# Token columns reordered so that each half holds eight meta tokens, with layer 1 on 256-wide halves and simplified layer-norm sums

A Trainium2 kernel in Tile, reviewed for correctness before it was run.

## The reference

~~~python
import math
import jax, jax.numpy as jnp
from jax import lax
import numpy as np
D_MODEL = 1024
BATCH = 1
SEQ = 512
DEPTH = 2
N_META = 16
N_A = DEPTH // 2
N_B = DEPTH - N_A
N_HEADS = 8
HEAD_DIM = D_MODEL // N_HEADS
D_FF = 2816
CONV_WIDTH = 3
BLOCK = 128
PAD = (-N_META) % BLOCK
LN_EPS = 1e-5
DEEPNORM_ALPHA = (2 * DEPTH) ** 0.25
DEEPNORM_BETA = (8 * DEPTH) ** -0.25
NEG_INF = -1e30
kernel_name = "yoco_shortconv_fox_macaron_deepnorm"
def layer_norm(x, g, b):
    xf = x.astype(jnp.float32)
    mu = jnp.mean(xf, axis=-1, keepdims=True)
    var = jnp.mean(jnp.square(xf - mu), axis=-1, keepdims=True)
    y = (xf - mu) * lax.rsqrt(var + LN_EPS) * g.astype(jnp.float32) + b.astype(jnp.float32)
    return y.astype(x.dtype)
def swiglu(x, wg, wu, wd):
    return (jax.nn.silu(x @ wg) * (x @ wu)) @ wd
def short_conv(x, w_in, w_conv, w_out):
    bgate, cgate, val = jnp.split(x @ w_in, 3, axis=-1)
    u = cgate * val
    y = lax.conv_general_dilated(
        u, w_conv[:, None, :].astype(u.dtype),
        window_strides=(1,), padding=[(CONV_WIDTH - 1, 0)],
        dimension_numbers=("NWC", "WIO", "NWC"),
        feature_group_count=D_MODEL)
    return (bgate * y) @ w_out
def shared_kv(h, kv_w, f_bias):
    bsz, L, _ = h.shape
    kvf = h @ kv_w
    k = kvf[..., :D_MODEL].reshape(bsz, L, N_HEADS, HEAD_DIM)
    v = kvf[..., D_MODEL:2 * D_MODEL].reshape(bsz, L, N_HEADS, HEAD_DIM)
    f_logit = (kvf[..., 2 * D_MODEL:] + f_bias).astype(jnp.float32)
    log_f = jax.nn.log_sigmoid(f_logit)
    pad4 = ((0, 0), (PAD, 0), (0, 0), (0, 0))
    k = jnp.pad(k, pad4).transpose(0, 2, 1, 3)
    v = jnp.pad(v, pad4).transpose(0, 2, 1, 3)
    log_f = jnp.pad(log_f, ((0, 0), (PAD, 0), (0, 0)))
    c = jnp.cumsum(log_f, axis=1).transpose(0, 2, 1)
    return k, v, c
def forgetting_attention(h, w_q, w_o, k, v, c):
    bsz, L, _ = h.shape
    Lp = L + PAD
    n_blocks = Lp // BLOCK
    scale = 1.0 / math.sqrt(HEAD_DIM)
    q = (h @ w_q).reshape(bsz, L, N_HEADS, HEAD_DIM)
    q = jnp.pad(q, ((0, 0), (PAD, 0), (0, 0), (0, 0))).transpose(0, 2, 1, 3)
    k_pos = jnp.arange(Lp)
    def one_block(i):
        start = i * BLOCK
        qb = lax.dynamic_slice_in_dim(q, start, BLOCK, axis=2)
        cq = lax.dynamic_slice_in_dim(c, start, BLOCK, axis=2)
        s = jnp.einsum("bhqd,bhkd->bhqk", qb, k).astype(jnp.float32) * scale
        s = s + cq[..., :, None] - c[..., None, :]
        q_pos = start + jnp.arange(BLOCK)
        mask = (k_pos[None, :] <= q_pos[:, None]) & (k_pos[None, :] >= PAD)
        s = jnp.where(mask, s, NEG_INF)
        p = jax.nn.softmax(s, axis=-1)
        return jnp.einsum("bhqk,bhkd->bhqd", p.astype(v.dtype), v)
    o = lax.map(one_block, jnp.arange(n_blocks))
    o = o.transpose(1, 0, 3, 2, 4).reshape(bsz, Lp, D_MODEL)[:, PAD:]
    return o @ w_o
def setup_inputs(seed: int = 0) -> dict:
    key = jax.random.key(seed)
    ks = jax.random.split(key, 20)
    f32 = jnp.float32
    def nrm(k, shape, scale):
        return jax.random.normal(k, shape, f32) * scale
    d_s = D_MODEL ** -0.5
    f_s = D_FF ** -0.5
    x = nrm(ks[0], (BATCH, SEQ, D_MODEL), 1.0)
    meta = nrm(ks[1], (N_META, D_MODEL), 1.0)
    ffn1_wg = nrm(ks[2], (DEPTH, D_MODEL, D_FF), d_s)
    ffn1_wu = nrm(ks[3], (DEPTH, D_MODEL, D_FF), d_s)
    ffn1_wd = nrm(ks[4], (DEPTH, D_FF, D_MODEL), f_s * DEEPNORM_BETA)
    ffn2_wg = nrm(ks[5], (DEPTH, D_MODEL, D_FF), d_s)
    ffn2_wu = nrm(ks[6], (DEPTH, D_MODEL, D_FF), d_s)
    ffn2_wd = nrm(ks[7], (DEPTH, D_FF, D_MODEL), f_s * DEEPNORM_BETA)
    ln_gain = 1.0 + nrm(ks[8], (DEPTH, 3, D_MODEL), 0.02)
    ln_bias = nrm(ks[9], (DEPTH, 3, D_MODEL), 0.02)
    conv_w_in = nrm(ks[10], (N_A, D_MODEL, 3 * D_MODEL), d_s)
    conv_w = nrm(ks[11], (N_A, CONV_WIDTH, D_MODEL), CONV_WIDTH ** -0.5)
    conv_w_out = nrm(ks[12], (N_A, D_MODEL, D_MODEL), d_s * DEEPNORM_BETA)
    w_k = nrm(ks[13], (D_MODEL, D_MODEL), d_s)
    w_v = nrm(ks[14], (D_MODEL, D_MODEL), d_s * DEEPNORM_BETA)
    w_f = nrm(ks[15], (D_MODEL, N_HEADS), d_s * 0.5)
    kv_w = jnp.concatenate([w_k, w_v, w_f], axis=1)
    f_bias = 3.0 + nrm(ks[16], (N_HEADS,), 0.5)
    attn_w_q = nrm(ks[17], (N_B, D_MODEL, D_MODEL), d_s)
    attn_w_o = nrm(ks[18], (N_B, D_MODEL, D_MODEL), d_s * DEEPNORM_BETA)
    return {"x": x, "meta": meta,
            "ffn1_wg": ffn1_wg, "ffn1_wu": ffn1_wu, "ffn1_wd": ffn1_wd,
            "ffn2_wg": ffn2_wg, "ffn2_wu": ffn2_wu, "ffn2_wd": ffn2_wd,
            "ln_gain": ln_gain, "ln_bias": ln_bias,
            "conv_w_in": conv_w_in, "conv_w": conv_w, "conv_w_out": conv_w_out,
            "kv_w": kv_w, "f_bias": f_bias,
            "attn_w_q": attn_w_q, "attn_w_o": attn_w_o}
def reference(x, meta, ffn1_wg, ffn1_wu, ffn1_wd, ffn2_wg, ffn2_wu, ffn2_wd,
              ln_gain, ln_bias, conv_w_in, conv_w, conv_w_out, kv_w, f_bias,
              attn_w_q, attn_w_o):
    bsz = x.shape[0]
    h = jnp.concatenate(
        [jnp.broadcast_to(meta.astype(x.dtype)[None], (bsz, N_META, D_MODEL)), x], axis=1)
    k_sh = v_sh = c_sh = None
    for l in range(DEPTH):
        h = layer_norm(DEEPNORM_ALPHA * h + 0.5 * swiglu(h, ffn1_wg[l], ffn1_wu[l], ffn1_wd[l]),
                       ln_gain[l, 0], ln_bias[l, 0])
        if l < N_A:
            mix = short_conv(h, conv_w_in[l], conv_w[l], conv_w_out[l])
        else:
            j = l - N_A
            mix = forgetting_attention(h, attn_w_q[j], attn_w_o[j], k_sh, v_sh, c_sh)
        h = layer_norm(DEEPNORM_ALPHA * h + mix, ln_gain[l, 1], ln_bias[l, 1])
        h = layer_norm(DEEPNORM_ALPHA * h + 0.5 * swiglu(h, ffn2_wg[l], ffn2_wu[l], ffn2_wd[l]),
                       ln_gain[l, 2], ln_bias[l, 2])
        if l == N_A - 1:
            k_sh, v_sh, c_sh = shared_kv(h, kv_w, f_bias)
    return h[:, N_META:]
_drawn_inputs = setup_inputs
def setup_inputs(seed=0):
    import zlib
    import numpy as np
    out = dict(_drawn_inputs(seed))
    spreads = {}
    factors = {'meta': 10.935, 'f_bias': 26.624, 'attn_w_q': 2.986}
    for name, (base, spread) in spreads.items():
        noise = np.random.default_rng([zlib.crc32(name.encode()), seed]).standard_normal(out[name].shape)
        drawn = base * np.exp(spread * noise) if base else spread * noise
        out[name] = __import__('jax').numpy.asarray(drawn.astype(out[name].dtype))
    for name, factor in factors.items():
        out[name] = (out[name] * factor).astype(out[name].dtype)
    return out
~~~

## The kernel before

This version passed the check below.

Parts that the change does not touch are left out, as marked.

~~~python
import math
from contextlib import ExitStack, contextmanager
import concourse.bass as bass
import concourse.tile as tile
from concourse import mybir
from concourse.masks import make_identity
from concourse._compat import with_exitstack
F32 = mybir.dt.float32
F32R = mybir.dt.float32r
I32 = mybir.dt.int32
AF = mybir.ActivationFunctionType
ALU = mybir.AluOpType
AX = mybir.AxisListType
PSUM = bass.MemoryType.PSUM
DRAM = bass.MemoryType.DRAM
P = 128
D = 1024
KD = D // P
S = 512
M = 16
T = S + M
FF = 2816
NF = FF // P
H = 8
DEPTH = 2
ALPHA = (2 * DEPTH) ** 0.25
EPS = 1e-5
NEG = -1e30
QSCALE = 1.0 / math.sqrt(P)
CHUNKS = ((0, 4), (4, 6), (10, 6), (16, 6))
LEAD = 3
LAG = (8, 12)
SOON = 600
AHEAD = 3
SPAN = (((0, 264), (264, 264)), ((16, 256), (272, 256), (16, 512)))
HW = 264
KH = KD // 2
@with_exitstack
def trunk_kernel(
    ctx: ExitStack,
    tc: tile.TileContext,
    x, meta,
    ffn1_wg, ffn1_wu, ffn1_wd, ffn2_wg, ffn2_wu, ffn2_wd,
    ln_gain, ln_bias, conv_w_in, conv_w, conv_w_out, kv_w, f_bias,
    attn_w_q, attn_w_o, out,
):
    nc = tc.nc
    cpool = ctx.enter_context(tc.tile_pool(name="cpool", bufs=1))
    act = ctx.enter_context(tc.tile_pool(name="act", bufs=1))
    xp = ctx.enter_context(tc.tile_pool(name="xp", bufs=14))
    hid = ctx.enter_context(tc.tile_pool(name="hid", bufs=12))
    rawp = ctx.enter_context(tc.tile_pool(name="rawp", bufs=3))
    wp = ctx.enter_context(tc.tile_pool(name="wp", bufs=5))
    gup = ctx.enter_context(tc.tile_pool(name="gup", bufs=8))
    nrm = ctx.enter_context(tc.tile_pool(name="nrm", bufs=1))
    tiny = ctx.enter_context(tc.tile_pool(name="tiny", bufs=2))
    dram = ctx.enter_context(tc.tile_pool(name="dram", bufs=1, space=DRAM))
    psp = ctx.enter_context(tc.tile_pool(name="psp", bufs=8, space=PSUM))
    def psum(name):
        return psp.tile([P, 512], F32, tag="ps", name=name)
    def htile(name, dtype=F32R):
        return hid.tile([P, T], dtype, tag="h", name=name)
    def gtile(name, n=T, dtype=F32):
        return gup.tile([P, T + 2], dtype, tag="g", name=name)[:, :n]
    def xtile(name, dtype=F32R):
        return xp.tile([P, KH, HW], dtype, tag="x", name=name)
    ident = cpool.tile([P, P], F32, name="ident")
    make_identity(nc, ident)
    ones_pre = cpool.tile([P, P], F32R, name="ones_pre")
    nc.gpsimd.memset(ones_pre.bitcast(F32), 1.0 / P)
    ones_all = cpool.tile([P, P], F32, name="ones_all")
    nc.gpsimd.memset(ones_all, 1.0 / D)
    tri = cpool.tile([P, P], F32, name="tri")
    nc.gpsimd.memset(tri, 0.0)
    nc.gpsimd.affine_select(
        out=tri, in_=tri, compare_op=ALU.is_ge, fill=NEG, base=0,
        pattern=[[-1, P]], channel_multiplier=1,
    )
    vecs = cpool.tile([P, 120], F32, name="vecs")
    fbias = cpool.tile([H, 1], F32, name="fbias")
    cqT = cpool.tile([P, 4, H], F32, name="cqT")
    y = act.tile([P, KD, T], F32, name="y")
    k_dram = dram.tile([H, P, T], F32, name="k_dram")
    v_dram = dram.tile([H, P, 5 * P], F32, name="v_dram")
    c_dram = dram.tile([H, T], F32, name="c_dram")
    def cols(t, h, layer):
        o, w = SPAN[layer][h]
        return t[:, :, o:o + w]
    newest = []
    recent = []
    hidden = []
    @contextmanager
    def behind(*after):
        with ExitStack() as stack:
            for ins in after:
                stack.enter_context(tc.issue_after(ins.ins))
            yield
    def split_w(src, shape, home=None):
# ... lines 99 to 101 left out
        else:
            wh = wp.tile([P, KD * P], F32R, tag="wh", name="wh")
            wl = wp.tile([P, KD * P], F32R, tag="wl", name="wl")
# ... lines 105 to 108 left out
        recent[:] = [nc.scalar.copy(a, src)]
        with behind(*newest[-1:]):
            recent.append(nc.vector.tensor_tensor(b, src, a.bitcast(F32), ALU.subtract))
        return a, b
    class Weights:
        def __init__(self, w_ap, r0, kn, c0, n):
            self.a, self.r0, self.kn, self.c0, self.n = w_ap, r0, kn, c0, n
            self.raw, self.got, self.home = {}, {}, {}
        def load(self, m):
            g = m // 2
            if g not in self.raw:
                raw = rawp.tile([P, KD, 256], F32, tag="raw", name="raw")
# ... lines 121 to 139 left out
    class Quads:
        def __init__(self, aps, home=None):
            self.aps, self.raws, self.got, self.home = aps, {}, {}, home
        def load(self, half, apart=False):
            if half not in self.raws:
                raw = rawp.tile([P, KD, 256], F32, tag="raw", name="raw")
# ... lines 146 to 152 left out
            return self.raws[half]
        def part(self, m, half):
            return self.load(half)[:, :, :, m * P:(m + 1) * P]
        def sums(self):
# ... lines 157 to 159 left out
            s = wp.tile([P, KD * P], F32, tag="ws", bufs=1, name="s")
# ... lines 161 to 181 left out
    waiting = []
    def later(n, fn):
        waiting.append([n, fn])
    def tick():
        for entry in waiting:
# ... lines 187 to 191 left out
    def flush():
        while waiting:
            tick()
    def gemms(jobs, ks, start=True, stop=True, chained=False):
        for k in ks:
            for ps, (wh, wl), (rh, rl) in jobs:
# ... lines 198 to 210 left out
    class Plain:
        def __init__(self, layer, early):
            self.layer = layer
            self.q = {}
            self.early = early
            self.late = lambda: None
        def made(self, h, m):
# ... lines 218 to 224 left out
            return split_x(a[:, k:k + 2, :w], b[:, k:k + 2, :w], yv[:, m:m + 2, :])
        def operands(self, h):
            w = SPAN[self.layer][h][1]
            return tuple(
                (lambda k, i=i: self.q[k // KH, h][i][:, k % KH, :w]) for i in range(2))
    class Mixed:
        def __init__(self, layer, left=None):
            self.layer, self.left = layer, left
            self.w = SPAN[layer][0][1]
            self.q = {}
        def tiles(self, name, k):
# ... lines 236 to 241 left out
            return tuple(t[:, k:k + 2, :self.w] for t in self.q[name])
        def part(self, i, j, k):
            return cols(y, j, self.layer)[:, i * KH + k:i * KH + k + 2, :]
        def made(self, h, m):
            i, k = m // KH, m % KH
            return split_x(*self.tiles(f"b{i + 1}{h + 1}", k), self.part(i, h, k))
        def early(self):
            pass
        def late(self):
# ... lines 251 to 271 left out
        def fourth(self):
            for k, t in self.t.items():
                nc.vector.scalar_tensor_tensor(t, t, -1.0, self.part(1, 0, k), ALU.mult, ALU.subtract)
                split_x(*self.tiles("t4", k), t)
        def __getitem__(self, name):
            if name == "b12":
                return tuple(
                    (lambda k, t=t: self.q["b12", t, k - k % 2][:, k % 2, :]) for t in ("xh", "xl"))
            a, b = self.q[name]
            return (lambda k: a[:, k, :self.w]), (lambda k: b[:, k, :self.w])
    def rsqrt(v, r, a):
        nc.vector.tensor_scalar(
            r.bitcast(I32), v.bitcast(I32), -0.5, 1597463007.0, ALU.mult, ALU.add)
        nc.vector.tensor_tensor(a, r, r, ALU.mult)
        nc.vector.scalar_tensor_tensor(a, a, -0.1875, v, ALU.mult, ALU.mult)
        nc.vector.scalar_tensor_tensor(r, a, 0.5625, r, ALU.add, ALU.mult)
        nc.vector.scalar_tensor_tensor(a, r, 64.0 / 9, r, ALU.mult, ALU.mult)
        nc.vector.tensor_tensor(v, v, a, ALU.mult)
        nc.vector.scalar_tensor_tensor(a, v, -10.0 / 3, v, ALU.add, ALU.mult)
        return nc.vector.scalar_tensor_tensor(r, a, 5.0, r, ALU.add, ALU.mult)
    class Norm:
        def __init__(self, layer, i, eps, to):
            self.layer, self.i, self.eps, self.to = layer, i, eps, to
            self.s1, self.s2, self.sq, self.early, self.last = {}, {}, {}, {}, {}
            self.chain = []
        def tmp(self, h, tag, bufs=2):
            w = SPAN[self.layer][h][1]
            return nrm.tile([P, HW], F32, tag=tag, bufs=bufs, name=tag)[:, :w]
        def pre(self, h, scale):
            yv = cols(y, h, self.layer)
            w = yv.shape[2]
            first = nrm.tile([P, HW], F32R, tag="first", bufs=1, name="first")[:, :w]
            nc.scalar.copy(first, yv[:, 0, :])
            def shift():
                pc = psum("pc")[:, :w]
                nc.tensor.matmul(pc, lhsT=ones_pre, rhs=first, start=True, stop=True)
                if scale is None:
                    cb = pc.unsqueeze(1).broadcast_to([P, KD, w])
                    nc.vector.tensor_tensor(yv, yv, cb, ALU.subtract)
                else:
                    cb = pc.unsqueeze(1).broadcast_to([P, KD - 1, w])
                    nc.vector.tensor_tensor(yv[:, 0, :], yv[:, 0, :], pc, ALU.subtract)
                    nc.vector.scalar_tensor_tensor(
                        yv[:, 1:, :], yv[:, 1:, :], scale, cb, ALU.mult, ALU.subtract)
                self.s2[h] = self.tmp(h, "s2")
                nc.scalar.activation(self.s2[h], yv[:, 0, :], AF.Square)
                for m, gather in self.early.pop(h, ()):
                    self.add(h, m, gather)
            later(10, shift)
        def add(self, h, m, gather):
            if h not in self.s2:
                self.early.setdefault(h, []).append((m, gather))
                return
            last = gather()
            if h == 1 and m == KD - 1:
                with behind(last, self.last[h]):
                    self.to.early()
            yv = cols(y, h, self.layer)
            if m == 1:
                self.s1[h] = self.tmp(h, "s1")
            sq = self.tmp(h, "sq", 4)
            nc.scalar.activation(sq, yv[:, m, :], AF.Square)
            if m == KD - 1:
                self.sq[h] = sq
                return
            with behind(*self.chain):
                nc.vector.tensor_tensor(
                    self.s1[h], yv[:, 0, :] if m == 1 else self.s1[h], yv[:, m, :], ALU.add)
                self.last[h] = nc.vector.tensor_tensor(self.s2[h], self.s2[h], sq, ALU.add)
        def post(self, h):
            yv = cols(y, h, self.layer)
            w = yv.shape[2]
            pd, pv = psum("pd")[:, :w], psum("pv")[:, :w]
            for ps, parts in ((pd, (yv[:, KD - 1, :], self.s1[h])), (pv, (self.sq[h], self.s2[h]))):
                for n, t in enumerate(parts):
                    nc.tensor.matmul(ps, lhsT=ones_all, rhs=t, start=n == 0, stop=n == 1)
            with tc.high_priority(offset=SOON):
                self.finish(h, pd, pv)
        def finish(self, h, pd, pv):
            yv = cols(y, h, self.layer)
            w = yv.shape[2]
            v = self.tmp(h, "v", 1)
            mean = pd.unsqueeze(1).broadcast_to([P, 2, w])
            nc.scalar.activation(v, pd, AF.Square)
            nc.vector.tensor_tensor(yv[:, 0:2, :], yv[:, 0:2, :], mean, ALU.subtract)
            nc.vector.scalar_tensor_tensor(v, pv, self.eps, v, ALU.add, ALU.subtract)
            r, a = self.tmp(h, "r", 1), self.tmp(h, "a", 1)
            last = rsqrt(v, r, a)
            self.chain = [last]
            rb = r.unsqueeze(1).broadcast_to([P, 2, w])
            for m in range(0, KD, 2):
                ym = yv[:, m:m + 2, :]
                if m:
                    with behind(last):
                        nc.vector.tensor_tensor(ym, ym, mean, ALU.subtract)
                nc.vector.tensor_tensor(ym, ym, rb, ALU.mult)
                for j in range(m, m + 2):
                    c = self.i * KD + j
# ... lines 370 to 376 left out
    def lagged(n, head, layer, group=1, tail=0):
# ... lines 378 to 381 left out
        return seq
    def products(seq, w, kn, operands, opened, layer, first=3):
        ks = list(range(kn - 2)) + [kn - 1, kn - 2]
        pss = {}
        def part(m, h, ks, start):
            if start:
                pss[m, h] = psum("pd_")[:, :SPAN[layer][h][1]]
            gemms([(pss[m, h], w(m), operands(h))], ks, start=start, stop=ks[-1] == kn - 2)
        if opened:
            first = 0
        elif first and kn <= KH:
            first += 1
        for m, h in seq[:first]:
            part(m, h, ks[:-1], True)
        for n, (m, h) in enumerate(seq):
            if (m, h) in opened:
                pss[m, h] = opened[m, h]
                gemms([(pss[m, h], w(m), operands(h))], [kn - 1], start=False)
            elif n < first:
                part(m, h, ks[-1:], False)
            else:
                part(m, h, ks, True)
            yield (m, h), pss.pop((m, h))
    def down(layer, w, kn, operands, first, norm, scale, opened=None, ahead=None):
        if norm:
            seq = [(m, h) for g in (range(LEAD), range(LEAD, KD)) for h in range(2) for m in g]
        else:
            seq = [mh for g in lagged(KD, 0, layer) for mh in g]
        if opened:
            seq = [(0, 1), (0, 0), (1, 1)] + [mh for mh in seq if mh not in ((0, 1), (0, 0), (1, 1))]
        for m in range(KD):
            w.load(m)
        if kn <= KH:
            w(0)
            with behind(*hidden):
                for m in range(2, KD, 2):
                    w(m)
        for n, ((m, h), ps) in enumerate(products(seq, w, kn, operands, opened or {}, layer)):
            if ahead and n == 2 * LEAD:
                for m_ in range(KD):
                    w(m_)
                ahead()
            ym = cols(y, h, layer)[:, m, :]
            if norm and m > 0:
                norm.add(h, m, lambda ym=ym, ps=ps: nc.vector.tensor_tensor(ym, ym, ps, ALU.add))
            elif first:
                nc.vector.scalar_tensor_tensor(ym, ym, scale, ps, ALU.mult, ALU.add)
            else:
                nc.vector.tensor_tensor(ym, ym, ps, ALU.add)
            if norm:
                if m == 0:
                    norm.pre(h, scale if first else None)
                if m == KD - 1:
                    later(LAG[h], lambda h=h: norm.post(h))
    class Unit:
        def __init__(self, quads, xs, outs):
            self.quads, self.xs, self.w = quads, xs, xs.w
            self.outs = outs
            self.t = {}
# ... lines 441 to 483 left out
    class Direct:
        def __init__(self, quads, xs, side=True):
            self.quads, self.xs, self.w, self.side = quads, xs, xs.w, side
        def half(self, h, finish):
            ps = {(j, m): psum(f"pc{j}{m}")[:, :self.w] for m in range(2) for j in range(2)}
            for n in range(2):
# ... lines 490 to 503 left out
    def first_four(quads):
        return lambda: [quads(n) for n in ("a11", "a21", "a12", "a22")]
    def run_units(units, finish, direct=None, after=None):
        if direct:
            xs = units[0].xs
# ... lines 509 to 516 left out
        units[i0].p2()
        for i, u in list(enumerate(units))[i0:]:
            nxt = units[i + 1] if i + 1 < len(units) else None
            u.p5()
            u.p6()
            u.p7()
            with behind(*(recent if direct and i == i0 else ())):
                if direct and i == i0:
                    xs.fourth()
                if nxt:
                    nxt.p1()
                u.p4()
                u.p3()
            finish(i, u)
            if after:
                after(i)
            if nxt:
                nxt.p2()
    def pair_quads(wg, wu, c0, home=None):
        return Quads([a[:, c0:c0 + 256] for a in (wg, wu)], home)
    def ffn(layer, wg, wu, wd, ln, xs, to, last=None, ready=None, ahead=None):
        norm = Norm(layer, ln, 4 * EPS, to) if not last else None
        o0, w = SPAN[xs.layer][0][0], xs.w
        for c, (f0, fn) in enumerate(CHUNKS):
            hh, hl = {}, {}
            def split_h(j, a, src, hh=hh, hl=hl):
                if j not in hh:
                    hh[j], hl[j] = htile("hh"), htile("hl")
                n = src.shape[1]
                hidden[:] = split_x(hh[j][:, o0 + a:o0 + a + n], hl[j][:, o0 + a:o0 + a + n], src)
                return hidden
            def finish(i, u, split_h=split_h):
                g = [u.t[0, m] for m in range(2)]
                v = [u.t[1, m] for m in range(2)]
# ... lines 551 to 565 left out
            for i in range(fn // 2):
                c0 = (f0 + 2 * i) * P
                q = ready[i] if ready and c == 0 else pair_quads(wg, wu, c0)
                if not ready or c or i:
                    units.append(Unit(q, xs, [lambda m: gtile("g"), lambda m: gtile("u")]))
                else:
                    units.append(Direct(q, xs, ln > 0))
            run_units(units, finish, direct if ready and c == 0 else None)
            def operands(h, hh=hh, hl=hl):
                o, w = SPAN[layer][h]
                return (lambda k: hh[k][:, o:o + w]), (lambda k: hl[k][:, o:o + w])
            wts = Weights(wd, f0 * P, fn, 0, KD)
            if last and c == len(CHUNKS) - 1:
                wts.home = {m: xtile for m in range(5, KD)}
                last(wts, fn, operands)
                return
            down(layer, wts, fn, operands, c == 0,
                 norm if c == len(CHUNKS) - 1 else None, 2 * ALPHA, None,
                 ahead if c == len(CHUNKS) - 1 else None)
    ctx.enter_context(tc.manual_schedule(engines={mybir.EngineType.PE}))
    f1 = [pair_quads(ffn1_wg[0], ffn1_wu[0], c, None if c else xtile) for c in (0, 256)]
    xs0 = Mixed(0, f1[1])
    first = f1[0]
    half = D // 2
    rows = ((0, P), (P, 120), (248, P), (376, P), (504, 8))
    mt = [htile("mt", F32)[:M, :half] for _ in range(2)]
    xt = [[htile("xt", F32)[:n, :half] for _ in range(2)] for _, n in rows]
    def load_x(queue, i, j):
        r0, n = rows[i]
        queue.dma_start(xt[i][j], x[0, r0:r0 + n, j * half:(j + 1) * half])
    for j in range(2):
        nc.sync.dma_start(mt[j], meta[:, j * half:(j + 1) * half])
        for i in range(2):
            load_x(nc.sync, i, j)
        first.load(j, j == 0)
    vr = gtile("vr", P)[:120]
    nc.gpsimd.dma_start(vr[0:48, :], ln_gain.rearrange("l i (m p) -> (l i m) p", p=P))
    nc.gpsimd.dma_start(vr[48:96, :], ln_bias.rearrange("l i (m p) -> (l i m) p", p=P))
    nc.gpsimd.dma_start(vr[96:120, :], conv_w[0].rearrange("j (m p) -> (j m) p", p=P))
    nc.gpsimd.dma_start(fbias, f_bias.unsqueeze(1))
    for j in range(2):
        for i in range(2, 5):
            load_x(nc.gpsimd, i, j)
    def turn_x(h, m):
        c0, w = SPAN[0][h]
        ps = psum("pt")
        parts = [(mt, M)] if h == 0 else []
        parts += [(xt[i], rows[i][1]) for i in ((0, 1) if h == 0 else (2, 3, 4))]
        o = 0
        for src, n in parts:
            nc.tensor.transpose(
                out=ps[:, o:o + n], in_=src[m // KH][:, (m % KH) * P:(m % KH + 1) * P],
                identity=ident[:n, :n])
            o += n
# ... lines 620 to 622 left out
    def turn_vecs():
        ps = psum("pvec")
        nc.tensor.transpose(out=ps[:, :120], in_=vr, identity=ident[:120, :120])
        nc.vector.tensor_copy(vecs, ps[:, :120])
    for m in range(KH):
        turn_x(0, m)
    for n in ("a11", "a21"):
        first(n)
    later(11, lambda: [first(n) for n in ("a12", "a22")])
    for h in range(2):
        for m in range(KH * (1 - h), KD):
            later(2 * m + 16 * h - 4, lambda h=h, m=m: turn_x(h, m))
    later(8 * KD, turn_vecs)
    w_in = [Weights(conv_w_in[0], 0, KD, j * D, KD) for j in range(3)]
    for j in range(3):
        w_in[j].home = {0: xtile}
    xc = Plain(0, lambda: (w_in[1](1), w_in[2](1), w_in[0](1)))
    ffn(0, ffn1_wg[0], ffn1_wu[0], ffn1_wd[0], 0, xs0, xc, ready=f1,
        ahead=lambda: (w_in[1](0), w_in[2](0), w_in[0](0)))
    zh, zl = {}, {}
    us = {}
    def ztile(d, i, name):
        if i not in d:
            if i < 6:
                d[i] = htile(name)
            else:
                t = xtile(name).rearrange("p k c -> p (k c)")
                d[6], d[7] = t[:, :T], t[:, T:2 * T]
        return d[i]
    def conv_u(i, h):
        o, w = SPAN[0][h]
        pc, pv = (psum(n)[:, :w] for n in ("pcc", "pcv"))
        def finish():
            if h == 0:
                us[i] = gtile("us", T + 2)
                nc.gpsimd.memset(us[i][:, 0:2], 0.0)
            cs = gtile("cs", w)
            nc.scalar.copy(cs, pc)
            nc.vector.tensor_tensor(us[i][:, 2 + o:2 + o + w], cs, pv, ALU.mult)
        xo = xc.operands(h)
        return [(pc, w_in[1](i), xo), (pv, w_in[2](i), xo)], finish
    def conv_b(i, h):
        o, w = SPAN[0][h]
        pb = psum("pcb")[:, :w]
        def finish():
            u = us[i]
            tap = lambda j: vecs[:, 96 + j * KD + i:96 + j * KD + i + 1]
            z = gtile("z", w)
            nc.scalar.mul(z, u[:, o:o + w], tap(0))
            for j in (1, 2):
                nc.vector.scalar_tensor_tensor(
                    z, u[:, o + j:o + j + w], tap(j), z, ALU.mult, ALU.add)
            nc.vector.tensor_tensor(z, z, pb, ALU.mult)
            split_x(ztile(zh, i, "zh")[:, o:o + w], ztile(zl, i, "zl")[:, o:o + w], z)
        return [(pb, w_in[0](i), xc.operands(h))], finish
    for h in range(2):
        for i in range(2):
            run([conv_u(i, h), conv_b(i, h)])
    for i in range(2, KD):
        for h in range(2):
            run([conv_u(i, h)])
            run([conv_b(i, h)])
    def z_operands(h):
        o, w = SPAN[0][h]
        return (lambda k: zh[k][:, o:o + w]), (lambda k: zl[k][:, o:o + w])
    f2 = [pair_quads(ffn2_wg[0], ffn2_wu[0], c, None if c else xtile) for c in (0, 256)]
    xs1 = Mixed(0, f2[1])
    down(0, Weights(conv_w_out[0], 0, KD, 0, KD), KD, z_operands, True,
         Norm(0, 1, EPS, xs1), ALPHA, ahead=first_four(f2[0]))
    kv_quads = [
        Quads([kv_w[:, j * D + i * 256:j * D + (i + 1) * 256] for j in range(2)], None if i else xtile)
        for i in range(H // 2)]
    xs2 = Mixed(0, kv_quads[1])
    ffn(0, ffn2_wg[0], ffn2_wu[0], ffn2_wd[0], 2, xs1, xs2, ready=f2, ahead=first_four(kv_quads[0]))
    def turn_v(head, vT):
        vk, vm = gtile("vk", 4 * P), tiny.tile([M, P], F32, tag="vm", name="vm")
        pt = psum("pvt")
        for t in range(4):
            nc.tensor.transpose(
                out=pt[:, t * P:(t + 1) * P], in_=vT[:, t * P:(t + 1) * P], identity=ident)
        nc.vector.tensor_copy(vk, pt)
        pm = psum("pvm")
        nc.tensor.transpose(out=pm[:M, :P], in_=vT[:, 4 * P:T], identity=ident)
        nc.vector.tensor_copy(vm, pm[:M, :P])
        nc.gpsimd.dma_start(
            v_dram[head, :, 0:4 * P].rearrange("p (t d) -> p t d", d=P),
            vk.rearrange("p (t d) -> p t d", d=P))
        nc.gpsimd.dma_start(v_dram[head, 0:M, 4 * P:5 * P], vm)
    def kv_store(i, m, kT, vT):
        head = 2 * i + m
        nc.gpsimd.dma_start(k_dram[head], kT)
        later(KD, lambda: turn_v(head, vT))
    def kv_done(i, u):
        for j in range(2):
            nc.scalar.mul(u.out(j, 1, 0), u.t["b"][j], -1.0)
        for m in range(2):
            kv_store(i, m, u.t[0, m], u.t[1, m])
    kv0 = {}
    def kv_direct(m, h, *pss):
        o, w = SPAN[0][h]
        for j, ps in enumerate(pss):
            if h == 0:
                kv0[j, m] = htile("kvT", F32)
            last = nc.scalar.copy(kv0[j, m][:, o:o + w], ps)
        if h == 1:
            kv_store(0, m, kv0[0, m], kv0[1, m])
        return [last]
    c_keep = nrm.tile([H, T], F32, name="c_keep")
    def gates(i):
        if i != 1:
            return
        fr = tiny.tile([P, KD, H], F32, tag="fr", bufs=1, name="fr")
        nc.gpsimd.dma_start(fr, kv_w[:, 2 * D:2 * D + H].rearrange("(k p) n -> p k n", p=P))
        fh = wp.tile([P, KD * P], F32R, tag="wh", name="fh").rearrange("p (k n) -> p k n", k=KD)
        fl = wp.tile([P, KD * P], F32R, tag="wl", name="fl").rearrange("p (k n) -> p k n", k=KD)
        nc.gpsimd.memset(fh.bitcast(F32), 0.0)
        nc.gpsimd.memset(fl.bitcast(F32), 0.0)
        fn = wp.tile([P, KD * P], F32R, tag="wh", name="fn").rearrange("p (k n) -> p k n", k=KD)
        fm = wp.tile([P, KD * P], F32R, tag="wl", name="fm").rearrange("p (k n) -> p k n", k=KD)
        nc.gpsimd.memset(fn.bitcast(F32), 0.0)
        nc.gpsimd.memset(fm.bitcast(F32), 0.0)
        nc.vector.tensor_copy(fh[:, :, 0:H], fr)
        nc.vector.tensor_tensor(fl[:, :, 0:H], fr, fh[:, :, 0:H].bitcast(F32), ALU.subtract)
        nc.vector.tensor_scalar(fn[:, :, 0:H], fh[:, :, 0:H].bitcast(F32), -1.0, None, ALU.mult)
        nc.vector.tensor_scalar(fm[:, :, 0:H], fl[:, :, 0:H].bitcast(F32), -1.0, None, ALU.mult)
        z = c_keep
        low = lambda a, b: (a[:, :KH], b[:, :KH])
        high = lambda a, b: (a[:, KH:], b[:, KH:])
        for h, parts in enumerate((
                ((low(fh, fl), "b11"), (high(fh, fl), "b21")),
                ((low(fn, fm), "t3"), (low(fh, fl), "b22"), (high(fh, fl), "b22")))):
            o, w = SPAN[0][h]
            ps = psum("pf")[:, :w]
            for n, (wt, name) in enumerate(parts):
                gemms([(ps, wt, xs2[name])], range(KH), start=n == 0, stop=n == len(parts) - 1)
            nc.vector.tensor_scalar(z[:, o:o + w], ps[:H, :], fbias, None, ALU.add)
        later(29 * KD, forget)
    def forget():
        z = c_keep
        e, q, q2, acc, c = (gtile(n)[:H] for n in ("e", "q", "q2", "acc", "c"))
        nc.scalar.activation(e, z, AF.Abs)
        nc.scalar.activation(e, e, AF.Exp, scale=-1.0)
        nc.vector.tensor_scalar(q, e, 2.0, None, ALU.add)
        nc.vector.reciprocal(q, q)
        nc.vector.tensor_tensor(q, q, e, ALU.mult)
        nc.vector.tensor_tensor(q2, q, q, ALU.mult)
        nc.vector.tensor_scalar(acc, q2, 1.0 / 17, None, ALU.mult)
        for n in (15, 13, 11, 9, 7, 5, 3):
            nc.vector.scalar_tensor_tensor(acc, acc, 1.0 / n, q2, ALU.add, ALU.mult)
        nc.vector.scalar_tensor_tensor(acc, acc, 1.0, q, ALU.add, ALU.mult)
        nc.vector.tensor_scalar(z, z, 0.0, None, ALU.min)
        nc.vector.scalar_tensor_tensor(z, acc, -2.0, z, ALU.mult, ALU.add)
        nc.vector.memset(e, 1.0)
        nc.vector.tensor_tensor_scan(c, e, z, 0.0, ALU.mult, ALU.add)
        nc.vector.tensor_copy(z, c)
        nc.gpsimd.dma_start(c_dram, c_keep)
    kv_units = []
    for i, q in enumerate(kv_quads):
        kv_units.append(Unit(
            q, xs2, [lambda m: htile("kT", F32), lambda m: htile("vT", F32)])
            if i else Direct(q, xs2))
    run_units(kv_units, kv_done, kv_direct, gates)
    def turn_c():
        for t in range(4):
            pt = psum("pct")
            nc.tensor.transpose(
                out=pt[:, :H], in_=c_keep[:, M + t * P:M + (t + 1) * P], identity=ident[:H, :H])
            nc.vector.tensor_copy(cqT[:, t, :], pt[:, :H])
    later(40 * KD, turn_c)
    q_w = Weights(attn_w_q[0], 0, KD, 0, H)
    q_w.home = {m: xtile for m in range(3)}
    xq = Plain(1, lambda: [q_w(m) for m in range(3, 5)])
    ffn(1, ffn1_wg[1], ffn1_wu[1], ffn1_wd[1], 3, xs2, xq, ahead=lambda: [q_w(m) for m in range(3)])
    opened = {}
    o_w = Weights(attn_w_o[0], 0, KD, 0, KD)
    qs, kts, vts, cks, ss, pTs, oh, ol = ({} for _ in range(8))
    def fetch(head):
        kts[head] = gtile("kt")
        nc.sync.dma_start(kts[head], k_dram[head])
        vt, v4 = gtile("vt", 4 * P), tiny.tile([M, P], F32, tag="v4", bufs=4, name="v4")
        vts[head] = vt, v4
        nc.sync.dma_start(
            vt.rearrange("p (t d) -> p t d", d=P),
            v_dram[head, :, 0:4 * P].rearrange("p (t d) -> p t d", d=P))
        nc.sync.dma_start(v4, v_dram[head, 0:M, 4 * P:5 * P])
        cks[head] = gtile("ck")
        nc.sync.dma_start(cks[head], c_dram[head:head + 1, :].broadcast_to([P, T]))
    def project(heads, parts):
        def unit(head, part):
            o, w = SPAN[1][part]
            ps = psum("pq")[:, :w]
            def finish():
                if part == 0:
                    qs[head] = htile("q", F32)
                nc.scalar.mul(qs[head][:, o:o + w], ps, QSCALE)
            return [(ps, q_w(head), xq.operands(part))], finish
        run([unit(head, part) for head in heads for part in parts])
    def scores(head):
        q, kt, ck = qs[head], kts[head], cks[head]
# ... lines 822 to 824 left out
        for t in range(4):
            n = M + (t + 1) * P
            s = place[t]
            for a, b in ((0, n),) if n <= 512 else ((0, 272), (272, n)):
                ps = psum("psc")[:, :b - a]
                nc.tensor.matmul(
                    ps, lhsT=q[:, M + t * P:M + (t + 1) * P], rhs=kt[:, a:b],
                    start=True, stop=True)
                nc.vector.scalar_tensor_tensor(
                    s[:, a:b], ps, cqT[:, t, head:head + 1], ck[:, a:b],
# ... lines 835 to 837 left out
            mx = tiny.tile([P, 1], F32, tag="mx", bufs=4, name="mx")
            nc.vector.tensor_reduce(mx, s, AX.X, ALU.max, negate=True)
            sm = tiny.tile([P, 1], F32, tag="sm", bufs=4, name="sm")
# ... lines 841 to 844 left out
    def turn(head):
        pT = [wp.tile([P, KD * P], F32, tag=tag, name="pT").rearrange("p (j q) -> p j q", j=2)
# ... lines 847 to 849 left out
        pE = tiny.tile([M, M], F32, tag="pE", bufs=2, name="pE")
# ... lines 851 to 869 left out
    def otile(d, head, name):
        if head not in d:
            if head < 4:
                d[head] = htile(name)
            else:
                t = xtile(name).rearrange("p k c -> p (k c)")
                d[head], d[head + 1] = t[:, :T], t[:, T:2 * T]
        return d[head]
    def mix(head):
        (pT, pE), (vt, v4) = pTs.pop(head), vts[head]
        po = psum("po")
        for j in range(4):
            q0 = max(0, j * P - M)
            nc.tensor.matmul(
                po[:, q0:S], lhsT=vt[:, j * P:(j + 1) * P], rhs=pT[j // 2][:, j % 2, q0:S],
                start=j == 0, stop=False)
        nc.tensor.matmul(po[:, S - M:S], lhsT=v4, rhs=pE, start=False, stop=True)
        split_x(otile(oh, head, "oh")[:, M:], otile(ol, head, "ol")[:, M:], po)
    def o_operands(h):
        o, w = SPAN[1][h]
        return (lambda k: oh[k][:, o:o + w]), (lambda k: ol[k][:, o:o + w])
    def ahead(ks):
        for m in range(AHEAD):
            if ks[0] == 0:
                opened[m, 0] = psum("po_")[:, :SPAN[1][0][1]]
            gemms([(opened[m, 0], o_w(m), o_operands(0))], ks, start=ks[0] == 0, stop=False)
    def step(head):
# ... lines 897 to 907 left out
    project(range(3), [1])
    q_w(5)
    step(0)
    for head in range(3, 7):
# ... lines 912 to 933 left out
    def last(w, kn, operands):
# ... lines 935 to 938 left out
        for h in range(2):
            yv = cols(y, h, 1)
            pt = {}
            st = tiny.tile([P, 2, 4, 6], F32, tag="st", name="st")
            def turn(m, yv=yv, pt=pt, st=st):
                g = m // 4
                for t in range(2):
# ... lines 946 to 953 left out
            def finish(h=h, pt=pt, st=st):
                mv = tiny.tile([P, 2, 2], F32, tag="mv", name="mv")
                for t in range(2):
                    nc.vector.bn_aggr(out=mv[:, t, :], in_=st[:, t, :, :])
                v, r, a = (tiny.tile([P, 2], F32, tag=n, name=n) for n in "vra")
# ... lines 959 to 977 left out
_INS = [
# ... lines 979 to 982 left out
_OUTS = [((1, 512, 1024), "float32")]
def kernel(**inputs):
# ... lines 985 to 991 left out
    for name in _INS:
        a = _np.ascontiguousarray(inputs[name])
        arrays[f"in_{name}_dram"] = a
        args.append(nc.dram_tensor(f"in_{name}_dram", a.shape, _mybir.dt.from_np(a.dtype), kind="ExternalInput").ap())
    for i, (shape, dtype) in enumerate(_OUTS):
        dt = _mybir.dt.from_np(_np.dtype(dtype))
        args.append(nc.dram_tensor(f"out_{i}_dram", shape, dt, kind="ExternalOutput").ap())
# ... lines 999 to 1004 left out
~~~

## The change

The change stores the 528 tokens as two halves of 264 columns, each with eight meta tokens in front of 256 sequence tokens. Layer 1's first feed-forward can then drop the meta columns from both halves and run its products 256 wide. The convolution, keys and gates are mapped back to true token order through `ORDER`, the values by the row slices in `turn_v`, and layer 1's hidden and attention tiles keep a flat order through `FLAT`. The layer norm now sums all eight row blocks on the vector engine, so each statistic needs one matmul, and the delayed work is retimed.

~~~diff
--- before.py
+++ after.py
@@ -28,12 +28,15 @@
 NEG = -1e30
 QSCALE = 1.0 / math.sqrt(P)
 CHUNKS = ((0, 4), (4, 6), (10, 6), (16, 6))
 LEAD = 3
-LAG = (8, 12)
+LAG = (11, 15)
 SOON = 600
 AHEAD = 3
-SPAN = (((0, 264), (264, 264)), ((16, 256), (272, 256), (16, 512)))
+SPAN = (((0, 264), (264, 264)), ((8, 256), (272, 256), (0, 512)))
+FLAT = (SPAN[0], ((16, 256), (272, 256), (16, 512)))
+M2 = M // 2
+ORDER = (((0, 264, 8),), ((0, 8, 0), (8, 256, 272)))
 HW = 264
 KH = KD // 2
 @with_exitstack
 def trunk_kernel(
@@ -80,11 +83,13 @@
     fbias = cpool.tile([H, 1], F32, name="fbias")
     cqT = cpool.tile([P, 4, H], F32, name="cqT")
     y = act.tile([P, KD, T], F32, name="y")
     k_dram = dram.tile([H, P, T], F32, name="k_dram")
-    v_dram = dram.tile([H, P, 5 * P], F32, name="v_dram")
+    v_dram = dram.tile([H, 5 * P, P], F32, name="v_dram")
     c_dram = dram.tile([H, T], F32, name="c_dram")
     def cols(t, h, layer):
+        if h == 2:
+            return t.rearrange("p k (s c) -> p k s c", s=2)[:, :, :, M2:]
         o, w = SPAN[layer][h]
         return t[:, :, o:o + w]
     newest = []
     recent = []
@@ -291,9 +296,9 @@
         return nc.vector.scalar_tensor_tensor(r, a, 5.0, r, ALU.add, ALU.mult)
     class Norm:
         def __init__(self, layer, i, eps, to):
             self.layer, self.i, self.eps, self.to = layer, i, eps, to
-            self.s1, self.s2, self.sq, self.early, self.last = {}, {}, {}, {}, {}
+            self.s1, self.s2, self.early = {}, {}, {}
             self.chain = []
         def tmp(self, h, tag, bufs=2):
             w = SPAN[self.layer][h][1]
             return nrm.tile([P, HW], F32, tag=tag, bufs=bufs, name=tag)[:, :w]
@@ -321,31 +326,27 @@
         def add(self, h, m, gather):
             if h not in self.s2:
                 self.early.setdefault(h, []).append((m, gather))
                 return
-            last = gather()
-            if h == 1 and m == KD - 1:
-                with behind(last, self.last[h]):
-                    self.to.early()
+            gather()
             yv = cols(y, h, self.layer)
             if m == 1:
                 self.s1[h] = self.tmp(h, "s1")
             sq = self.tmp(h, "sq", 4)
             nc.scalar.activation(sq, yv[:, m, :], AF.Square)
-            if m == KD - 1:
-                self.sq[h] = sq
-                return
             with behind(*self.chain):
                 nc.vector.tensor_tensor(
                     self.s1[h], yv[:, 0, :] if m == 1 else self.s1[h], yv[:, m, :], ALU.add)
-                self.last[h] = nc.vector.tensor_tensor(self.s2[h], self.s2[h], sq, ALU.add)
+                last = nc.vector.tensor_tensor(self.s2[h], self.s2[h], sq, ALU.add)
+            if h == 1 and m == KD - 1:
+                with behind(last):
+                    self.to.early()
         def post(self, h):
             yv = cols(y, h, self.layer)
             w = yv.shape[2]
             pd, pv = psum("pd")[:, :w], psum("pv")[:, :w]
-            for ps, parts in ((pd, (yv[:, KD - 1, :], self.s1[h])), (pv, (self.sq[h], self.s2[h]))):
-                for n, t in enumerate(parts):
-                    nc.tensor.matmul(ps, lhsT=ones_all, rhs=t, start=n == 0, stop=n == 1)
+            for ps, t in ((pd, self.s1[h]), (pv, self.s2[h])):
+                nc.tensor.matmul(ps, lhsT=ones_all, rhs=t, start=True, stop=True)
             with tc.high_priority(offset=SOON):
                 self.finish(h, pd, pv)
         def finish(self, h, pd, pv):
             yv = cols(y, h, self.layer)
@@ -410,9 +411,9 @@
         if opened:
             seq = [(0, 1), (0, 0), (1, 1)] + [mh for mh in seq if mh not in ((0, 1), (0, 0), (1, 1))]
         for m in range(KD):
             w.load(m)
-        if kn <= KH:
+        if kn <= KH and layer == 0:
             w(0)
             with behind(*hidden):
                 for m in range(2, KD, 2):
                     w(m)
@@ -420,9 +421,11 @@
             if ahead and n == 2 * LEAD:
                 for m_ in range(KD):
                     w(m_)
                 ahead()
-            ym = cols(y, h, layer)[:, m, :]
+            ym = cols(y, h, layer)[:, m]
+            if h == 2:
+                ps = ps.rearrange("p (s c) -> p s c", s=2)
             if norm and m > 0:
                 norm.add(h, m, lambda ym=ym, ps=ps: nc.vector.tensor_tensor(ym, ym, ps, ALU.add))
             elif first:
                 nc.vector.scalar_tensor_tensor(ym, ym, scale, ps, ALU.mult, ALU.add)
@@ -535,9 +538,9 @@
     def pair_quads(wg, wu, c0, home=None):
         return Quads([a[:, c0:c0 + 256] for a in (wg, wu)], home)
     def ffn(layer, wg, wu, wd, ln, xs, to, last=None, ready=None, ahead=None):
         norm = Norm(layer, ln, 4 * EPS, to) if not last else None
-        o0, w = SPAN[xs.layer][0][0], xs.w
+        o0, w = FLAT[layer][0][0], xs.w
         for c, (f0, fn) in enumerate(CHUNKS):
             hh, hl = {}, {}
             def split_h(j, a, src, hh=hh, hl=hl):
                 if j not in hh:
@@ -571,9 +574,9 @@
                 else:
                     units.append(Direct(q, xs, ln > 0))
             run_units(units, finish, direct if ready and c == 0 else None)
             def operands(h, hh=hh, hl=hl):
-                o, w = SPAN[layer][h]
+                o, w = FLAT[layer][h]
                 return (lambda k: hh[k][:, o:o + w]), (lambda k: hl[k][:, o:o + w])
             wts = Weights(wd, f0 * P, fn, 0, KD)
             if last and c == len(CHUNKS) - 1:
                 wts.home = {m: xtile for m in range(5, KD)}
@@ -586,32 +589,30 @@
     f1 = [pair_quads(ffn1_wg[0], ffn1_wu[0], c, None if c else xtile) for c in (0, 256)]
     xs0 = Mixed(0, f1[1])
     first = f1[0]
     half = D // 2
-    rows = ((0, P), (P, 120), (248, P), (376, P), (504, 8))
-    mt = [htile("mt", F32)[:M, :half] for _ in range(2)]
-    xt = [[htile("xt", F32)[:n, :half] for _ in range(2)] for _, n in rows]
-    def load_x(queue, i, j):
-        r0, n = rows[i]
-        queue.dma_start(xt[i][j], x[0, r0:r0 + n, j * half:(j + 1) * half])
+    mt = [[htile("mt", F32)[:M2, :half] for _ in range(2)] for _ in range(2)]
+    xt = [[htile("xt", F32)[:, :half] for _ in range(2)] for _ in range(4)]
+    def load_x(queue, h, j):
+        c = slice(j * half, (j + 1) * half)
+        r0 = ORDER[h][0][2]
+        queue.dma_start(mt[h][j], meta[r0:r0 + M2, c])
+        for i in range(2 * h, 2 * h + 2):
+            queue.dma_start(xt[i][j], x[0, i * P:(i + 1) * P, c])
     for j in range(2):
-        nc.sync.dma_start(mt[j], meta[:, j * half:(j + 1) * half])
-        for i in range(2):
-            load_x(nc.sync, i, j)
+        load_x(nc.sync, 0, j)
         first.load(j, j == 0)
     vr = gtile("vr", P)[:120]
     nc.gpsimd.dma_start(vr[0:48, :], ln_gain.rearrange("l i (m p) -> (l i m) p", p=P))
     nc.gpsimd.dma_start(vr[48:96, :], ln_bias.rearrange("l i (m p) -> (l i m) p", p=P))
     nc.gpsimd.dma_start(vr[96:120, :], conv_w[0].rearrange("j (m p) -> (j m) p", p=P))
     nc.gpsimd.dma_start(fbias, f_bias.unsqueeze(1))
     for j in range(2):
-        for i in range(2, 5):
-            load_x(nc.gpsimd, i, j)
+        load_x(nc.gpsimd, 1, j)
     def turn_x(h, m):
         c0, w = SPAN[0][h]
         ps = psum("pt")
-        parts = [(mt, M)] if h == 0 else []
-        parts += [(xt[i], rows[i][1]) for i in ((0, 1) if h == 0 else (2, 3, 4))]
+        parts = ((mt[h], M2), (xt[2 * h], P), (xt[2 * h + 1], P))
         o = 0
         for src, n in parts:
             nc.tensor.transpose(
                 out=ps[:, o:o + n], in_=src[m // KH][:, (m % KH) * P:(m % KH + 1) * P],
@@ -649,17 +650,19 @@
                 t = xtile(name).rearrange("p k c -> p (k c)")
                 d[6], d[7] = t[:, :T], t[:, T:2 * T]
         return d[i]
     def conv_u(i, h):
-        o, w = SPAN[0][h]
+        w = SPAN[0][h][1]
         pc, pv = (psum(n)[:, :w] for n in ("pcc", "pcv"))
         def finish():
             if h == 0:
                 us[i] = gtile("us", T + 2)
                 nc.gpsimd.memset(us[i][:, 0:2], 0.0)
             cs = gtile("cs", w)
             nc.scalar.copy(cs, pc)
-            nc.vector.tensor_tensor(us[i][:, 2 + o:2 + o + w], cs, pv, ALU.mult)
+            for c, n, t in ORDER[h]:
+                nc.vector.tensor_tensor(
+                    us[i][:, 2 + t:2 + t + n], cs[:, c:c + n], pv[:, c:c + n], ALU.mult)
         xo = xc.operands(h)
         return [(pc, w_in[1](i), xo), (pv, w_in[2](i), xo)], finish
     def conv_b(i, h):
         o, w = SPAN[0][h]
@@ -667,22 +670,33 @@
         def finish():
             u = us[i]
             tap = lambda j: vecs[:, 96 + j * KD + i:96 + j * KD + i + 1]
             z = gtile("z", w)
-            nc.scalar.mul(z, u[:, o:o + w], tap(0))
+            for c, n, t in ORDER[h]:
+                nc.scalar.mul(z[:, c:c + n], u[:, t:t + n], tap(0))
             for j in (1, 2):
-                nc.vector.scalar_tensor_tensor(
-                    z, u[:, o + j:o + j + w], tap(j), z, ALU.mult, ALU.add)
+                for c, n, t in ORDER[h]:
+                    nc.vector.scalar_tensor_tensor(
+                        z[:, c:c + n], u[:, t + j:t + j + n], tap(j), z[:, c:c + n],
+                        ALU.mult, ALU.add)
             nc.vector.tensor_tensor(z, z, pb, ALU.mult)
             split_x(ztile(zh, i, "zh")[:, o:o + w], ztile(zl, i, "zl")[:, o:o + w], z)
-        return [(pb, w_in[0](i), xc.operands(h))], finish
+        bs[i].append(finish)
+        return [(pb, w_in[0](i), xc.operands(h))], lambda: None
+    bs = {i: [] for i in range(KD)}
+    def conv_z(i):
+        for finish in bs.pop(i):
+            finish()
     for h in range(2):
         for i in range(2):
             run([conv_u(i, h), conv_b(i, h)])
+            if h == 1:
+                conv_z(i)
     for i in range(2, KD):
         for h in range(2):
             run([conv_u(i, h)])
             run([conv_b(i, h)])
+        conv_z(i)
     def z_operands(h):
         o, w = SPAN[0][h]
         return (lambda k: zh[k][:, o:o + w]), (lambda k: zl[k][:, o:o + w])
     f2 = [pair_quads(ffn2_wg[0], ffn2_wu[0], c, None if c else xtile) for c in (0, 256)]
@@ -703,15 +717,22 @@
         nc.vector.tensor_copy(vk, pt)
         pm = psum("pvm")
         nc.tensor.transpose(out=pm[:M, :P], in_=vT[:, 4 * P:T], identity=ident)
         nc.vector.tensor_copy(vm, pm[:M, :P])
-        nc.gpsimd.dma_start(
-            v_dram[head, :, 0:4 * P].rearrange("p (t d) -> p t d", d=P),
-            vk.rearrange("p (t d) -> p t d", d=P))
-        nc.gpsimd.dma_start(v_dram[head, 0:M, 4 * P:5 * P], vm)
+        vk = vk.rearrange("p (t d) -> p t d", d=P)
+        v = v_dram[head]
+        nc.gpsimd.dma_start(v[M2:M2 + 2 * P, :].rearrange("(t p) d -> p t d", p=P), vk[:, 0:2, :])
+        nc.gpsimd.dma_start(v[M2 + 2 * P:M + 2 * P, :], vk[0:M2, 2, :])
+        nc.gpsimd.dma_start(v[0:M2, :], vk[M2:M, 2, :])
+        nc.gpsimd.dma_start(v[M + 2 * P:3 * P, :], vk[M:P, 2, :])
+        nc.gpsimd.dma_start(v[3 * P:4 * P, :], vk[:, 3, :])
+        nc.gpsimd.dma_start(v[4 * P:T, :], vm)
     def kv_store(i, m, kT, vT):
         head = 2 * i + m
-        nc.gpsimd.dma_start(k_dram[head], kT)
+        for h in range(2):
+            for c, n, t in ORDER[h]:
+                c += SPAN[0][h][0]
+                nc.gpsimd.dma_start(k_dram[head, :, t:t + n], kT[:, c:c + n])
         later(KD, lambda: turn_v(head, vT))
     def kv_done(i, u):
         for j in range(2):
             nc.scalar.mul(u.out(j, 1, 0), u.t["b"][j], -1.0)
@@ -754,11 +775,15 @@
             o, w = SPAN[0][h]
             ps = psum("pf")[:, :w]
             for n, (wt, name) in enumerate(parts):
                 gemms([(ps, wt, xs2[name])], range(KH), start=n == 0, stop=n == len(parts) - 1)
-            nc.vector.tensor_scalar(z[:, o:o + w], ps[:H, :], fbias, None, ALU.add)
-        later(29 * KD, forget)
+            for c, n, t in ORDER[h]:
+                nc.vector.tensor_scalar(z[:, t:t + n], ps[:H, c:c + n], fbias, None, ALU.add)
+        later(32 * KD, forget)
     def forget():
+        with behind(*hidden):
+            log_gates()
+    def log_gates():
         z = c_keep
         e, q, q2, acc, c = (gtile(n)[:H] for n in ("e", "q", "q2", "acc", "c"))
         nc.scalar.activation(e, z, AF.Abs)
         nc.scalar.activation(e, e, AF.Exp, scale=-1.0)
@@ -788,12 +813,18 @@
             nc.tensor.transpose(
                 out=pt[:, :H], in_=c_keep[:, M + t * P:M + (t + 1) * P], identity=ident[:H, :H])
             nc.vector.tensor_copy(cqT[:, t, :], pt[:, :H])
     later(40 * KD, turn_c)
+    class Cut:
+        def __init__(self, xs, layer):
+            self.xs, self.layer = xs, layer
+            self.o, self.w = SPAN[layer][0]
+        def __getitem__(self, name):
+            return tuple((lambda k, f=f: f(k)[:, self.o:self.o + self.w]) for f in self.xs[name])
     q_w = Weights(attn_w_q[0], 0, KD, 0, H)
     q_w.home = {m: xtile for m in range(3)}
     xq = Plain(1, lambda: [q_w(m) for m in range(3, 5)])
-    ffn(1, ffn1_wg[1], ffn1_wu[1], ffn1_wd[1], 3, xs2, xq, ahead=lambda: [q_w(m) for m in range(3)])
+    ffn(1, ffn1_wg[1], ffn1_wu[1], ffn1_wd[1], 3, Cut(xs2, 1), xq, ahead=lambda: [q_w(m) for m in range(3)])
     opened = {}
     o_w = Weights(attn_w_o[0], 0, KD, 0, KD)
     qs, kts, vts, cks, ss, pTs, oh, ol = ({} for _ in range(8))
     def fetch(head):
@@ -802,15 +833,15 @@
         vt, v4 = gtile("vt", 4 * P), tiny.tile([M, P], F32, tag="v4", bufs=4, name="v4")
         vts[head] = vt, v4
         nc.sync.dma_start(
             vt.rearrange("p (t d) -> p t d", d=P),
-            v_dram[head, :, 0:4 * P].rearrange("p (t d) -> p t d", d=P))
-        nc.sync.dma_start(v4, v_dram[head, 0:M, 4 * P:5 * P])
+            v_dram[head, 0:4 * P, :].rearrange("(t p) d -> p t d", p=P))
+        nc.sync.dma_start(v4, v_dram[head, 4 * P:T, :])
         cks[head] = gtile("ck")
         nc.sync.dma_start(cks[head], c_dram[head:head + 1, :].broadcast_to([P, T]))
     def project(heads, parts):
         def unit(head, part):
-            o, w = SPAN[1][part]
+            o, w = FLAT[1][part]
             ps = psum("pq")[:, :w]
             def finish():
                 if part == 0:
                     qs[head] = htile("q", F32)
@@ -885,9 +916,9 @@
                 start=j == 0, stop=False)
         nc.tensor.matmul(po[:, S - M:S], lhsT=v4, rhs=pE, start=False, stop=True)
         split_x(otile(oh, head, "oh")[:, M:], otile(ol, head, "ol")[:, M:], po)
     def o_operands(h):
-        o, w = SPAN[1][h]
+        o, w = FLAT[1][h]
         return (lambda k: oh[k][:, o:o + w]), (lambda k: ol[k][:, o:o + w])
     def ahead(ks):
         for m in range(AHEAD):
             if ks[0] == 0:
~~~

## The check

The check is the build for the chip, then a run in the instruction-level simulator with its race detector on. The run must end, and the outputs must be finite and agree with the reference within bounds. The ways it can end:

A. it passes
B. a data race: two accesses to the same memory (SBUF, PSUM or DRAM) that nothing orders, a PSUM bank conflict among them
C. a semaphore race: a wait that different increments can meet, or an increment or clear that is not ordered with a wait and can change what the wait sees
D. deadlock or hang: instructions wait on each other for ever, whether the build finds the cycle, the simulator stops, or the run times out
E. NaN or inf turns up in an output or on the way
F. wrong values: finite, but they differ from the reference by more than the check allows
G. a read of memory that was never written or still holds another tile's data, or an access out of bounds
H. the build refuses the kernel: no space, an operand or instruction that the hardware rules do not allow, or a check of the builder such as low-precision accumulation
I. the chip stops the program with an error

## The review, before the run

**Column map.** `ORDER` sends half 0 columns 0..263 to tokens 8..271. In half 1, columns 0..7 go to tokens 0..7 and columns 8..263 to tokens 272..527. All 528 tokens are covered once. `load_x` takes `meta[8:16]` for half 0 and `meta[0:8]` for half 1, each with two 128-row blocks of x. `turn_x` fills 8+128+128 = 264 columns. The input tiles number 4+8 = 12, which equals `hid` bufs.

**Convolution.** Half 0 now needs tokens 6 and 7 from half 1, and half 1 needs tokens 270 and 271 from half 0. Both `conv_b` finishes therefore go into `bs[i]` and run in `conv_z(i)`, after both `conv_u` halves of that `i`. Token t sits at `us[t+2]`. The largest read is `u[:, 274:530]`, inside T+2 = 530, and the smallest, `u[:, 0:8]`, takes the zeroed pad.

PSUM: at the first half-1 run, `pb(0,0)` and `pb(1,0)` are held, plus `pc`, `pv` and `pb(0,1)`, making five. The norm's `pd` and `pv` raise that to at most seven of eight. For later `i`, six banks are enough. No `conv_z` waits for later PE work.

**Keys, values, gates.**
- `k_dram` gets columns 0..263 at 8, 264..271 at 0 and 272..527 at 272, so every column is written.
- `vk` blocks 0 and 1 go to rows 8..263. Block 2 splits into 264..271, 0..7 and 272..383. Block 3 goes to 384..511 and `vm` to 512..527.
- `fetch` reads exactly rows 0..527. Rows 528..639 are neither written nor read.
- `c_keep` is filled in token order before the scan, so `turn_c` and the `c_dram` broadcast stay valid. The DRAM tensors are pool tiles, so their dependencies are tracked.

**Layer 1 spans.** `Cut` takes `[:, 8:264]` of each 264-wide operand, giving w = 256. With `o0` = 16 the hidden tiles fill 16..527, which is what `FLAT[1]` reads, including (16, 512). Columns 0..15 of `hh` are unwritten and unread. For `h == 2`, `cols` gives [P, KD, 2, 256], and `ps.rearrange("p (s c) -> p s c", s=2)` matches it. Norm sequences use only h = 0 and 1. `project`, `o_operands` and `operands` all use `FLAT`.

**Norm.** `s1` starts as y0+y1 and now adds m = 2..7. `s2` starts as y0² and adds seven squares. The single matmuls with `start=True, stop=True` give the same mean and square mean. `last` is bound before `behind(last)`. `sq` is consumed at once, so slot pressure falls.

**Timers.** The start-up timers fit one tick per k and job. On that count `post(1)` at 15 falls inside the next phase's half-0 work: 32 ticks for `Direct`, 48 for the convolution, and probably 24 for three projected heads. `post(0)` at 11 lies inside the five half-1 products, at least 30 ticks.

`forget` moves to 256 ticks after `gates`: about 104 of remaining kv units, 112 of chunk-0 units, then the down product. That puts it near the end of that product or at the first product of the next unit. Its five `gup` tiles plus a few unit tiles fit eight slots, and it waits for nothing later on PE. Its `behind(*hidden)` edges point at earlier instructions. `turn_c` comes about 168 ticks after `forget`.

**Weights.** Dropping the early splits in layer 1 leaves lazy calls inside `part`, as the six-block chunks already do. At most four or so are live, against five bufs.

**Least trust.** The omitted lines that may use `SPAN[1]` as an origin: the `direct` callback in `ffn`, the `last` function's output rows, and `lagged`. An offset such as `SPAN[1][h][0] - M` would now be -8. The visible `split_h` adds `o0` separately to the offset it is given, and `last` iterates over two halves of 256, so this looks safe. The second doubt is `forget`'s slot timing.

Chances: A 0.86, B 0.01, C 0.01, D 0.03, E 0.01, F 0.03, G 0.02, H 0.03, I 0.00.

Forecast: A

## The result

The version passed the check. It also gave the right result on a Trainium2 chip.

## Which parts matter

Each of these was run through the same check:

- the change without its part at lines 424 to 608 (from `ym = cols(y, h, layer)[:, m, :]`) of the kernel before: was refused by the build ("IndexError: too many indices for AP: access pattern is 1-dimensional, but 2 were indexed /   line 1030, in kernel: trunk_kernel(tc, *args) /   line 628, in trunk_kernel: turn_x(0, m)")

## Why

**One reordering, undone at each place that needs token order.** Half 0 holds tokens 8..271. Half 1 holds tokens 0..7 and then 272..527. `ORDER = (((0, 264, 8),), ((0, 8, 0), (8, 256, 272)))` states this as (column, count, token). The three groups cover 264 + 8 + 256 = 528 tokens, each once. `load_x` agrees: `r0 = ORDER[h][0][2]` is 8 and then 0, so the meta rows are 8..15 and 0..7.

**The equal cut.** Layer 1 uses operands that may combine the two halves, so column c must be droppable in both. Eight meta columns lead each half, and `f(k)[:, self.o:self.o + self.w]` with (8, 256) drops them together. Cutting 16 from half 0 and none from half 1 would combine columns that do not match (not run).

**Convolution.** Half 0 starts at `u[:, 8:272]`, which needs tokens 6 and 7, written by half 1. Half 1 needs tokens 270 and 271 from half 0. `bs[i].append(finish)` holds both finishes until `conv_z(i)`, after both `conv_u` halves of that `i`. Calling the half-0 finish at once would read `us[i]` columns not yet written (not run). The price is that `pb` of half 0 stays in PSUM longer; the pass shows that eight banks suffice.

**Keys, values, gates.** In `kv_store`, `c += SPAN[0][h][0]` turns a column within the half into a column of `kT`; without it, half 1 would store half 0's columns (not run). In `turn_v`, stored block 2 (columns 256..383) holds three token ranges, written to rows 264..271, 0..7 and 272..383. With the other three writes, rows 0..527 are complete, and `fetch` reads exactly those. The DRAM tensors are pool tiles, so Tile orders the stores before the loads. The gates reach `c_keep` in token order before `tensor_tensor_scan`, as a cumulative sum requires.

**Two sets of spans.** `y` keeps the stored order, so layer 1 starts at 8 and 272. Layer 1's hidden, query and attention tiles use token order, so `FLAT[1]` starts at 16 and 272. `o0` = 16 makes `split_h` write from where the operands read. The joined span works because `cols` skips eight columns in each half and `ps.rearrange("p (s c) -> p s c", s=2)` gives PSUM the same 2 × 256 shape.

**Norm.** `s1` and `s2` now take m = 7 as well, so one matmul with `start=True, stop=True` replaces a two-matmul group. Had `add` still returned for `m == KD - 1` before those two additions, each statistic would lack one row block (not run).

**The run with a part left out.** Without the part at lines 424 to 608, the old flat `mt` list meets the new `turn_x`. `mt[h]` is then one tile, `src[m // KH]` takes one row of it, and the two further indices fail: "access pattern is 1-dimensional, but 2 were indexed". This shows only that the loading lists and `turn_x` must change together. The build stopped there, so it says nothing about the `FLAT` and `h == 2` edits in the same part.

**Not settled.** No run isolates `LAG`, the move of `forget` to `32 * KD`, its `behind(*hidden)` edges, or the `layer == 0` condition in `down`. Their need and their effect on speed are not shown.

## On a chip

The race detector reported nothing between the now more numerous `v_dram` and `k_dram` stores, issued from gpsimd, and the loads in `fetch`, issued from sync. On a chip those loads must wait for the stores' completion: the Trainium skill's "DMA: Bandwidth & Descriptors" page says that the full completion count is what shows that the data has landed. The code leaves that wait to Tile, and the chip run reported above gave the right result. That one report does not show every timing or input.

## The review in hindsight

The forecast was right. It was decided by carrying the column map through the visible consumers with numbers: the conv reads at tokens 6, 7, 270 and 271, the three-way split of value block 2, and `FLAT` against `SPAN` in layer 1. It also found the deferral in `conv_z` and counted the banks that it holds.

One step was thin. For `Cut` the review checked only the width: it "takes `[:, 8:264]` of each 264-wide operand, giving w = 256". It did not ask why the same slice suits operands that combine both halves. The answer was in its own column map: eight meta columns lead each half.

The timer figures rest on a tick rate that the review itself marked as fitted, and the first of its two stated doubts concerned omitted lines. The pass closes those doubts without confirming the estimates.

## What to carry to other kernels

When a change reorders the columns of an activation, list every consumer that depends on neighbours, on a running sum or on absolute position, and check the mapping at each with the first and last index. Check that work needing data from a later group is issued after that group, and count the PSUM banks that the wait keeps occupied. A producer and a consumer that share a nested list must change together; here the mismatch was refused at build. Where one slice is applied to operands that combine several groups, confirm that the positions it removes are unwanted in every group.
